# A change to a kernel

A Trainium2 kernel in raw Bass. Each change is traced through the code before it is run; then its result is given, and at the end why.

## The inputs

From the reference program:

~~~python
D_MODEL = 1024
BATCH = 1
SEQ = 256
DEPTH = 2
GRID_W = 64
CTX_LEN = 256
N_HEADS = 8
N_KV_HEADS = 2
HEAD_DIM = 64
GROUP = N_HEADS // N_KV_HEADS
ATTN_W = N_HEADS * HEAD_DIM
KV_W = N_KV_HEADS * HEAD_DIM
CONV_W = D_MODEL // 2
CONV_K = 3
WINDOW = 128
BLOCK = 128
D_FF = 2816
ROPE_THETA = 10000.0
EPS = 1e-6
N_MOD = 9
NEG_INF = -1e30
PROJ_SIZES = (ATTN_W, KV_W, KV_W, CONV_W, CONV_W, CONV_W, D_MODEL, D_MODEL)
PROJ_W = ATTN_W + 2 * KV_W + 3 * CONV_W + 2 * D_MODEL
kernel_name = 'hybrid_dit_gqa_sink_shortconv_macaron'
_drawn_inputs = setup_inputs
def setup_inputs(seed: int = 0) -> dict:
    key = jax.random.key(seed)
    ks = jax.random.split(key, 20)
    def nrm(k, shape, scale):
        return jax.random.normal(k, shape, jnp.float32) * scale
    return {
        'x': nrm(ks[0], (BATCH, SEQ, D_MODEL), 1.0),
        'c': nrm(ks[1], (BATCH, D_MODEL), 1.0),
        'ctx': nrm(ks[2], (BATCH, CTX_LEN, D_MODEL), 1.0),
        'c_ctx': nrm(ks[3], (D_MODEL,), 1.0),
        'w_ada': nrm(ks[4], (DEPTH, D_MODEL, N_MOD * D_MODEL), 0.5 * D_MODEL ** -0.5),
        'b_ada': nrm(ks[5], (DEPTH, N_MOD * D_MODEL), 0.02),
        'norm_w': 1.0 + nrm(ks[6], (DEPTH, 3, D_MODEL), 0.02),
        'ffn1_wi': nrm(ks[7], (DEPTH, D_MODEL, 2 * D_FF), D_MODEL ** -0.5),
        'ffn1_wo': nrm(ks[8], (DEPTH, D_FF, D_MODEL), D_FF ** -0.5),
        'w_in': nrm(ks[9], (DEPTH, D_MODEL, PROJ_W), D_MODEL ** -0.5),
        'conv_w': nrm(ks[10], (DEPTH, CONV_K, CONV_W), CONV_K ** -0.5),
        'sink': nrm(ks[11], (DEPTH, N_HEADS), 0.5),
        'w_oa': nrm(ks[12], (DEPTH, ATTN_W, D_MODEL), ATTN_W ** -0.5),
        'w_ob': nrm(ks[13], (DEPTH, CONV_W, D_MODEL), CONV_W ** -0.5),
        'w_out': nrm(ks[14], (DEPTH, D_MODEL, D_MODEL), D_MODEL ** -0.5),
        'ffn2_wi': nrm(ks[15], (DEPTH, D_MODEL, 2 * D_FF), D_MODEL ** -0.5),
        'ffn2_wo': nrm(ks[16], (DEPTH, D_FF, D_MODEL), D_FF ** -0.5),
        'final_norm_w': 1.0 + nrm(ks[17], (D_MODEL,), 0.02),
    }
def setup_inputs(seed=0):
    import zlib
    import numpy as np
    out = dict(_drawn_inputs(seed))
    spreads = {}
    factors = {'ctx': 3.357, 'norm_w': 4.582, 'sink': 8.0, 'final_norm_w': 2.88}
    for name, (base, spread) in spreads.items():
        noise = np.random.default_rng([zlib.crc32(name.encode()), seed]).standard_normal(out[name].shape)
        drawn = base * np.exp(spread * noise) if base else spread * noise
        out[name] = __import__('jax').numpy.asarray(drawn.astype(out[name].dtype))
    for name, factor in factors.items():
        out[name] = (out[name] * factor).astype(out[name].dtype)
    return out
~~~

## The kernel

This version passes the check below. Parts that the changes do not touch are left out, as marked.

~~~python
from contextlib import ExitStack
import numpy as np
import concourse.bass as bass
from concourse import mybir
P = 128
F32 = mybir.dt.float32
F32R = mybir.dt.float32r
ALU = mybir.AluOpType
ACT = mybir.ActivationFunctionType
AX_X = mybir.AxisListType.X
D = 1024
DC = D // P
SEQ = 256
CTX = 256
TOK = SEQ + CTX
DEPTH = 2
NMOD = 9
HEADS, KV_HEADS, HD = 8, 2, 64
# ... lines 19 to 24 left out
FC = DFF // P
GROUPS = FC // 2
# ... lines 27 to 32 left out
C0 = B0 + CONV_W
U0 = C0 + CONV_W
GA0 = U0 + CONV_W
GB0 = GA0 + D
RING = 4
PIECE = 8 * P
V_NORM, V_CONV, V_FIN, V_C = 0, 48, 72, 80
V_BADA = 96
NVEC = V_BADA + DEPTH * NMOD * DC
def shape_constants():
    d = np.arange(P) % HD
    t = np.arange(SEQ)
    pos = np.where((d < HD // 2)[:, None], (t // GRID_W)[None, :], (t % GRID_W)[None, :]).astype(np.float32)
    inv = (np.float32(10000.0) ** (-(d % (HD // 4)).astype(np.float32) / np.float32(HD // 4))).astype(np.float32)
    ang = (pos * inv[:, None]).astype(np.float32)
    rot = np.zeros((P, P))
    for i in range(P):
        if i % (HD // 2) < HD // 4:
            rot[i + HD // 4, i] = -1.0
        else:
            rot[i - HD // 4, i] = 1.0
    q, k = np.arange(P)[:, None], np.arange(P)[None, :]
    return np.concatenate([np.cos(ang), np.sin(ang), rot, np.eye(P), np.full((P, P), 1.0 / D),
                           np.where(k <= q, 0.0, NEG), np.where(k >= q, 0.0, NEG)], axis=1).astype(np.float32)
N_CONST = 2 * SEQ + 5 * P
# ... lines 58 to 63 stand in the diff
WI_P, WO_P, OA_P, OB_P, OUT_P = 4 * GROUPS, FC, CC, CC, DC
UNITS = ["kv", "q0", "q1", "c0", "u0", "b0", "c1", "u1", "b1"] + [f"g{i}" for i in range(8)]
PROJ_P = 2 * len(UNITS)
ACT_UNITS = [u for u, k in enumerate(UNITS) if k[0] in "qkcg"]
DVE_UNITS = [u for u, k in enumerate(UNITS) if k[0] in "ub"]
def piece_plan():
    first, n, ways = {}, 0, []
    for l in range(DEPTH):
        for name, count in (("wi1", WI_P), ("wo1", WO_P), ("proj", PROJ_P), ("oa", OA_P), ("ob", OB_P),
                            ("out", OUT_P), ("wi2", WI_P), ("wo2", WO_P)):
            first[name, l] = n
            ways += [4 if name == "proj" and j in (1, 3, 4, 5) else 2 if name == "oa" else 1 for j in range(count)]
            n += count
    at, loaded = [0] * RING, []
    for j, w in enumerate(ways):
        at[j % RING] += 16 * w
        loaded.append(at[j % RING])
    return first, loaded, n
FIRST, LOADED, PIECES = piece_plan()
ADA_BATCHES = ((0, "wi", 2, 4), (0, "wo", 6, 2), (1, "wi", 8, 4), (1, "wo", 12, 2), (2, "wi", 14, 4))
def ada_batch(f, which):
    return next((b for b, (g, w, _, _) in enumerate(ADA_BATCHES) if (g, w) == (f, which)), None)
QUARTERS = 4
def ada_before(b):
    return sum(count for _, _, _, count in ADA_BATCHES[:b])
def ada_ready(u):
    if u < 2:
        return QUARTERS
    return QUARTERS + 2 * (1 + next(b for b, (_, _, first, count) in enumerate(ADA_BATCHES) if first <= u < first + count))
HEAD0 = (8, 9)
PAIRS = 4
def bank_of(m):
    return (m + 4) % 8
def build(nc, x, c, ctx, c_ctx, w_ada, b_ada, norm_w, ffn1_wi, ffn1_wo, w_in, conv_w, sink, w_oa, w_ob, w_out,
          ffn2_wi, ffn2_wo, final_norm_w, consts, out):
    stack = ExitStack()
    with stack:
        def sb(name, shape, dt=F32):
            return stack.enter_context(nc.sbuf_tensor(name, shape, dt))
        def sem(name):
            return stack.enter_context(nc.semaphore(name))
        X = sb("X", [P, DC, TOK])
        with ExitStack() as r:
            r.enter_context(nc.sbuf_tensor("h_lead", [P, LEAD], F32))
            hH = r.enter_context(nc.sbuf_tensor("hH", [P, DC, TOK], F32R))
            hL = r.enter_context(nc.sbuf_tensor("hL", [P, DC, TOK], F32R))
# ... lines 110 to 134 left out
        with ExitStack() as r:
            acc = r.enter_context(nc.sbuf_tensor("acc", [P, 2, D], F32))
            with ExitStack() as s:
                GH = s.enter_context(nc.sbuf_tensor("GH", [P, FC, TOK], F32R))
# ... lines 139 to 142 left out
            with ExitStack() as s:
                s.enter_context(nc.sbuf_tensor("products_front", [P, FC - 6, TOK], F32))
# ... lines 145 to 147 left out
                s.enter_context(nc.sbuf_tensor("products_mid", [P, 1 + FC - 4, TOK], F32))
                adaC = s.enter_context(nc.sbuf_tensor("adaC", [P, 2, D], F32))
            with ExitStack() as s:
                s.enter_context(nc.sbuf_tensor("before_squares", [P, 36, TOK], F32))
                sqT = s.enter_context(nc.sbuf_tensor("sqT", [P, 4, TOK], F32))
            with ExitStack() as s:
                def mb(name, shape, dt=F32):
                    return s.enter_context(nc.sbuf_tensor(name, shape, dt))
                QS = mb("QS", [P, HEADS, TOK], F32R)
# ... lines 157 to 161 left out
                PT = mb("PT", [P, 4, TOK])
# ... lines 163 to 168 left out
            with ExitStack() as s:
# ... lines 170 to 172 left out
                s.enter_context(nc.sbuf_tensor("around_rows", [P, 9, P], F32))
# ... lines 174 to 177 left out
        by_pair = QS[:].rearrange("p (b r) t -> p b r t", r=2)
        OH, OL = by_pair[:, :, 0], by_pair[:, :, 1]
        ps = [stack.enter_context(nc.psum_tensor(f"ps{i}", [P, TOK], F32)) for i in range(4)]
        scored = stack.enter_context(nc.psum_tensor("scored", [P, 2, TOK], F32))
        turned = stack.enter_context(nc.psum_tensor("turned", [P, 2, TOK], F32))
# ... lines 183 to 253 left out
        def h_count(v, m, hf=None):
            hf = halves(T_NORM[v]) - 1 if hf is None else hf
            return DC * norm_half(v, 0) + h_order(v).index((m, hf)) + 1
        def h_of(v):
            return (nearH, nearL) if v == 4 else (hH, hL)
# ... lines 259 to 264 left out
        def h_span(v, hf):
            at = hf * SEQ + (SHORT_AT if T_NORM[v] == SEQ else 0)
# ... lines 267 to 277 left out
        def out_span(l, j):
            return slice(SEQ, TOK) if j == 2 else span(TOK if l == 0 else SEQ) if l else slice(0, SEQ)
        def chunk_halves(l, name):
            return 2 if name == "wo1" or (l == 0 and name in ("out", "wo2")) else 1
        def wait_chunk(eng, l, name, m, hf=0):
            names = ("wo1", "oa", "ob", "out", "wo2")
# ... lines 284 to 287 left out
            else:
                pieces = {"wo1": WO_P, "oa": OA_P, "ob": OB_P, "out": OUT_P, "wo2": WO_P}[name]
                eng.wait_ge(w_used, FIRST[name, l] + pieces)
# ... lines 291 to 308 left out
        blank = hL[:, DC - 1, TOK - P:TOK].bitcast(F32)
        block = stack.enter_context(nc.Block())
        @block.sync
        def _(sp):
# ... lines 313 to 315 left out
            def first_ada(q):
                for kk, dst in enumerate((ada0a[:], ada0b[:, 0:4]) if q < 2 else (ada0b[:, 4:8], xin[:])):
                    for j in range(2):
                        at, col = j * TOK + q % 2 * SEQ, j * D + q * SEQ
                        sp.dma_start(dst[:, :, at:at + SEQ],
                                     w_ada[0].rearrange("(k p) n -> p k n", p=P)[:, 4 * kk:4 * kk + 4, col:col + SEQ]
                                     ).then_inc(ada0_loaded[2 * q + kk], 16)
# ... lines 323 to 328 left out
            def load_columns(n0, j, src, kh, col, i=0):
                slot_free(n0, j, i)
                s = (n0 + j) % RING
                sp.dma_start(raw[:, s, :].rearrange("p (k n) -> p k n", k=4),
                             src.rearrange("(k p) n -> p k n", p=P)[:, 4 * kh:4 * kh + 4, bass.ds(col, 2 * P)]
# ... lines 334 to 338 left out
            def ffn_loads(l, name, wi, wo):
                n0 = FIRST["wi" + name, l]
                def group(i, half):
                    for j in range(2 * half, 2 * half + 2):
                        load_columns(n0, j, wi, half, i * (2 * P) + (j % 2) * DFF, i)
                group(0, 0)
# ... lines 345 to 348 left out
                group(0, 1)
# ... lines 350 to 354 left out
                with sp.Fori(1, GROUPS) as i:
                    group(i, 0)
                    group(i, 1)
                n0 = FIRST["wo" + name, l]
                with sp.Fori(0, FC // RING) as i:
# ... lines 360 to 363 left out
            for l in range(DEPTH):
                ffn_loads(l, "1", ffn1_wi[l], ffn1_wo[l])
                n0 = FIRST["proj", l]
                wv = w_in[l].rearrange("(k p) n -> p k n", p=P)
                for j in range(18):
                    u, kh = (j % 2, j // 2) if j < 4 else divmod(j, 2)
                    kind = UNITS[u]
                    i = int(kind[1]) if kind != "kv" else 0
                    if kind[0] == "q":
                        n = n0 + j
                        slot_free(n, 0)
                        dst = raw[:, n % RING, :].rearrange("p (k b r d) -> p k b r d", k=4, b=2, r=2)
                        for b in range(2):
                            for r in range(2):
                                col = Q0 + (2 * i + b + 4 * r) * HD
                                sp.dma_start(dst[:, :, b, r, :], wv[:, 4 * kh:4 * kh + 4, col:col + HD]
                                             ).then_inc(loaded[n % RING], 16)
                    else:
                        col = {"k": K0, "b": B0, "c": C0, "u": U0}[kind[0]] + 2 * P * i
                        load_columns(n0 + j, 0, w_in[l], kh, col)
                with sp.Fori(0, 4) as i:
                    for j in range(4):
                        load_columns(n0 + 18, j, w_in[l], j % 2, i * (4 * P) + (j // 2) * 2 * P + GA0, i)
                for b in range(4):
                    n = FIRST["oa", l] + b
# ... lines 389 to 392 left out
                for k in range(4):
                    load_rows(FIRST["ob", l], k, w_ob[l], k)
                for k in range(DC):
                    load_rows(FIRST["out", l], k, w_out[l], k)
# ... lines 397 to 405 left out
        def _(pool):
            def load_ada(b):
                f, which, first, count = ADA_BATCHES[b]
# ... lines 409 to 411 left out
                elif which == "wi":
                    pool.wait_ge(w_used, FIRST["wi" + name, f // 2])
                else:
                    pool.wait_ge(w_used, FIRST["wo" + name, f // 2])
                for u in range(count):
                    l, j = divmod(first + u, NMOD)
# ... lines 418 to 424 left out
                for hf in range(halves(T_NORM[v])):
                    q = norm_half(v, hf)
                    for i, (m, k) in enumerate(((0, 1), (2, 3), (0, 2)) + (((0, 4),) if beneath(v) else ())):
                        if i < 2:
                            pool.wait_ge(sq_done, DC * q + k + 1)
                        elif i == 2:
                            pool.wait_ge(sq_four, four_count(v, hf) + 2)
                        else:
                            pool.wait_ge(sq_four, four_count(v, hf) + 3)
                            pool.wait_ge(sq_pair, 2 * q + 1)
                        nc.gpsimd.tensor_tensor(squares[m][:, side(hf)], squares[m][:, side(hf)],
                                                squares[k][:, side(hf)], ALU.add).then_inc(sq_four, 1)
            for b in range(4):
                pool.wait_ge(sq_done, 2 * b + 2)
                nc.gpsimd.tensor_tensor(T[:, b, 0:SEQ], T[:, b, 0:SEQ], T[:, b, SEQ:TOK], ALU.add).then_inc(sq_four, 1)
            load_ada(0)
            load_ada(1)
            add_squares(1)
            add_squares(2)
            load_ada(2)
            load_ada(3)
            add_squares(3)
            load_ada(4)
            for v in range(4, 7):
                add_squares(v)
# ... lines 450 to 458 stand in the diff
                wait(pe, row_out, q)
                for k in range(DC):
                    if k % 4 == 0:
                        pe.wait_ge(ada0_loaded[2 * q + k // 4], 32)
                    for h in range(2):
                        g = 2 * (k % 2) + h
                        at = h * TOK + q % 2 * SEQ
                        last = mm(ps[5][32 * g:32 * g + 2, 0:SEQ], cact[:, :, k], ada0[8 * (q // 2) + k][:, at:at + SEQ],
                                  start=(k < 2), stop=(k >= DC - 2), skip_group_check=True)
                last.then_inc(ada_used, 1)
            def ada_turn(n):
                pe.wait_ge(row_out, n + 1)
                wait(pe, ada_out, n)
                for q in range(2):
                    last = nc.tensor.transpose(ps[6][:, q * P:(q + 1) * P], rowS[:, q * P:(q + 1) * P], ident)
                last.then_inc(ada_T, 1)
            def ada_spread_out(b):
                count = ADA_BATCHES[b][3]
                sums = (rowS[:, 0:2 * D // 32 * count] if ADA_BATCHES[b][1] == "wi" else
                        late_sums[:].rearrange("p u v c -> p (u v c)"))
                pe.wait_ge(sel_set, 1)
                pe.wait_ge(ada_folded, ada_before(b + 1))
                pe.wait_ge(ada_out, QUARTERS + 2 * b)
                for r in range(4):
                    last = mm(ps[6][32 * r:32 * r + 32, 0:2 * DC * count], sel[:],
# ... lines 484 to 488 left out
            def opening(n0, v, ts, mids={}, between=None, ahead={}):
                nh = halves(T_NORM[v])
                banks = lambda j: 2 * (j % 2)
                def weights(j, k, b):
                    return slice(k * 2 * P + b * P, k * 2 * P + (b + 1) * P)
                def chunk(js, kk, cols, rows, mid=None, first=None):
                    for j in js:
                        s = (n0 + j) % RING
                        if v == 0 and kk == 0:
                            pe.wait_ge(half_lo, j + 1)
                        if v == 0 and kk in (2, 4):
                            pe.wait_ge(lo_done, j + 1)
                        for b in range(2):
                            w = weights(j, kk % 4, b)
                            mm(ps[banks(j) + b][:, cols], wH[:, s, w], h_of(v)[0][:, kk, rows], start=(kk == 0 and cols.start == 0), stop=False,
                               skip_group_check=True)
                            if v == 0 and b == 1 and j == js[0] and first is not None:
                                first()
                            mm(ps[banks(j) + b][:, cols], wL[:, s, w], h_of(v)[0][:, kk, rows], start=False, stop=False,
                               skip_group_check=True)
                        if v > 0 and j == js[0] and first is not None:
                            first()
                    if mid is not None:
                        mid()
                    pe.wait_ge(h_lo, h_count(v, kk) if cols.stop - cols.start == TOK or kk >= 4 else h_count(v, kk, cols.start // SEQ))
                    for j in js:
                        s = (n0 + j) % RING
                        for b in range(2):
                            last = mm(ps[banks(j) + b][:, cols], wH[:, s, weights(j, kk % 4, b)], h_of(v)[1][:, kk, rows],
                                      start=False, stop=(kk == DC - 1), skip_group_check=True)
                    return last
                if v == 0:
                    for js, kks in (([0, 1], range(4)), ([2, 3], (4, 5)), ([2], (6, 7)), ([3], (6, 7))):
                        for kk in kks:
                            if kk in ahead:
                                ahead[kk]()
                            pe.wait_ge(h_hi, h_count(v, kk))
                            last = chunk(js, kk, slice(0, TOK), slice(0, TOK), first=mids.get(kk))
                        if kks[-1] in (3, 7):
                            last.then_inc(w_used, len(js))
                    return
                for hf in range(nh):
                    pe.wait_ge(x_ready, x_count(v, 4, nh - 1))
                    both = [j for j in (0, 1) if hf < halves(ts[j])]
                    pe.wait_ge(lo_done, n0 + both[-1] + 1)
                    for kk in range(4):
                        pe.wait_ge(h_hi, h_count(v, kk, hf))
                        last = chunk(both, kk, side(hf), h_span(v, hf), mids.get((hf, kk, "within")))
                    if hf == 0 and between is not None:
                        between()
                last.then_inc(w_used, 2)
                for kk in (4, 6):
                    for j in (2, 3):
                        t = ts[j - 2]
                        pe.wait_ge(lo_done, n0 + j + 1)
                        for k in (kk, kk + 1):
                            pe.wait_ge(h_hi, h_count(v, k))
# ... lines 546 to 552 stand in the diff
                for k in range(4):
                    kk = 4 * kh + k
# ... lines 555 to 563 stand in the diff
                    if bank_wait is not None:
                        bank_wait(m)
# ... lines 566 to 572 stand in the diff
            def last_rows(n0, k, ra, rb, t, v):
                pe.wait_ge(lo_done, n0 + k + 2)
                nh = halves(t)
                for hf in range(nh):
                    rows = span(t) if nh == 1 else side(hf)
                    for at, m in enumerate(TURN):
                        if hf == 1:
                            pe.wait_ge(x_ready, x_count(v, at, 0))
                        for kk in (k, k + 1):
                            s = (n0 + kk) % RING
                            ws = slice(m * P, (m + 1) * P)
                            last = triple(ps[bank_of(m)][:, side(hf)], wH[:, s, ws], wL[:, s, ws], ra[:, kk, rows],
                                          rb[:, kk, rows], False, kk == k + 1, False)
                        if at < DC - 1 or hf < nh - 1:
                            last.then_inc(acc_mm, 1)
                        if hf == 1 and at == 2:
                            mean_squares(v, 0)
                        if hf == 1 and at == 5:
                            spread_roots(v, 0)
                last.then_inc(w_used, 2)
                if v == 5:
                    pe.wait_ge(x_ready, x_count(v, 1))
                    single_sum(v, 0)
                    keep_busy(BUSY[0])
                    for m in (4, 6, 7):
# ... lines 598 to 608 left out
            def single_sum(v, m):
# ... lines 610 to 617 left out
                for tb in range(2):
                    last = mm(ps[4][:, tb * P:(tb + 1) * P], squares[m][:, tb * P:(tb + 1) * P], meanM,
# ... lines 620 to 633 left out
            def keep_busy(n):
                for _ in range(n):
                    mm(ps[0][:, 0:P], ident, cst[:, 0:P], start=True, stop=True, skip_group_check=True)
            def mean_squares(v, hf):
                q = norm_half(v, hf)
                wait(pe, x_ready, x_count(v, DC - 1 if hf else 0, halves(T_NORM[v]) - 1))
                for m in sum_tiles(v):
# ... lines 641 to 644 left out
                    for tb in range(2):
                        cs = slice(hf * SEQ + tb * P, hf * SEQ + (tb + 1) * P)
                        last = mm(ps[norm_bank(hf)][:, 2 * tb:2 * tb + 2], squares[m][:, cs], meanM[:, 0:2],
                                  start=(m == 0 and tb == 0), stop=(m == 6), skip_group_check=True)
                last.then_inc(mean_mm, 1)
            def mean_first(hf, b):
# ... lines 651 to 654 left out
                for tb in range(2):
                    at = hf * SEQ + tb * P
                    last = mm(ps[4][:, at:at + P], first_squares[hf][:, b, tb * P:(tb + 1) * P], meanM,
                              start=(hf == 0 and b == 0 and tb == 0), stop=(b == 3), skip_group_check=True)
                if (hf, b) == (1, 3):
                    last.then_inc(mean_mm, 2)
            def stir(n, bank=7):
                for _ in range(n):
                    mm(ps[bank][:, 0:P], blank, blank, start=True, stop=True, skip_group_check=True)
            def spread_roots(v, hf):
                pe.wait_ge(rms_inv, norm_half(v, hf) + 1 if v > 0 else 2)
                for tb in range(2):
                    last = nc.tensor.transpose(ps[norm_bank(hf)][:, tb * P:(tb + 1) * P],
                                               root[:, hf, 1, 2 * tb:2 * tb + 1].broadcast_to([P, P]), ident)
                last.then_inc(rms_row, 1)
            def second_norm(v):
                return {(0, 1, "within"): lambda: mean_squares(v, 1), (0, 2, "within"): lambda: spread_roots(v, 1)}
            def ffn(f, v):
                l, name = f // 2, "12"[f % 2]
                t = T_NORM[v]
                n0 = FIRST["wi" + name, l]
                def first_group():
                    if n0 > 0:
                        opening(n0, v, (t, t), second_norm(v) if halves(t) == 2 else {},
                                (lambda: ada_late(v)) if v == 3 else None)
# ... lines 680 to 697 stand in the diff
                        group(i)
                    group(GROUPS - 2, b)
                    group(GROUPS - 1)
                n0 = FIRST["wo" + name, l]
                if b is not None:
                    pe.wait_ge(ada_out, QUARTERS + 2 * (b + 1))
                def bank_wait(m):
                    if m == 4:
                        pe.wait_ge(a_out, 2 * GROUPS * (f + 1))
                    if m == 6:
                        pe.wait_ge(g_silu, 2 * GROUPS * (f + 1))
                pe.wait_ge(g_lo, 2 * GROUPS * (f + 1) - 2)
                for j in range(RING):
                    rows_piece(n0, j, j, GH, GL, t, j == 0, False, bank_wait=bank_wait if j == 0 else None)
                with pe.Fori(1, FC // RING) as i:
                    for j in range(RING):
                        rows_piece(n0, j, i * RING + j, GH, GL, t, False, False, i)
                pe.wait_ge(g_lo, 2 * GROUPS * (f + 1))
                last_rows(n0, FC - 2, GH, GL, t, v + 1)
            def rope(l, bi):
                pe.wait_ge(in_c, 48)
                o = (bi + 1) % 5
                pe.wait_ge(proj_act, 26 * l + (1 if bi == 4 else 3 + bi))
                if o >= 2:
                    pe.wait_ge(rope_done, 5 * l + o - 1)
                mm(ps[4 + o % 2][:, 0:SEQ], rotM, T[:, min(bi, 3), 0:SEQ], start=True, stop=True).then_inc(rope_mm, 1)
# ... lines 724 to 730 left out
            def scores(l, i):
# ... lines 732 to 739 left out
                for q in range(2 if j == 2 else 1):
                    qs = slice((j + q) * P, (j + q + 1) * P)
                    dst = slice(0, TOK) if j < 2 else slice(q * CTX, (q + 1) * CTX)
                    for n in range(2):
                        for r in range(2):
                            last = mm(scored[:, r, dst], QS[:, 2 * b + r, qs], KD[:, r, n, keys],
# ... lines 746 to 760 left out
            def weigh_values(l, i):
# ... lines 762 to 765 left out
                for kb in range(nk):
                    for r in range(2):
                        rows = slice(r * HD, (r + 1) * HD)
                        if j == 2:
                            src, dst = PT[:, 2 * r, kb * CTX:(kb + 1) * CTX], turned[rows, 0, 0:SEQ]
                        else:
                            src = PT[:, 2 * r:2 * r + 2, kb * P:(kb + 1) * P]
                            dst = turned[rows, 0, 0:SEQ].rearrange("p (t q) -> p t q", t=2)
                        last = mm(dst, VT32[:, (2 if j == 2 else 0) + kb, rows], src, start=(kb == 0),
                                  stop=(kb == nk - 1), skip_group_check=True)
                last.then_inc(pv_mm, 1)
            def mixers(l):
                v = 3 * l + 1
                t = TOK if l == 0 else SEQ
                n0 = FIRST["proj", l]
                opening(n0, v, (TOK, t), second_norm(v),
                        (lambda: ada_late(v)) if v == 1 else None)
                for h in range(4, PROJ_P):
                    u, kh = h // 2, h % 2
                    if h == 4:
                        if l == 0:
                            pe.wait_ge(ada_out, ada_ready(7))
                        rope(l, 4)
                    if h in (5, 7):
                        rope(l, h - 5)
                        rope(l, h - 4)
                    if h == 5:
                        for tb in range(4):
                            last = nc.tensor.transpose(ps[6][:, tb * P:(tb + 1) * P], V32[:, tb * P:(tb + 1) * P],
                                                       ident)
                        last.then_inc(v_T, 1)
                    i = due(l, h, 3)
                    if i is not None and i % tiles(l) > 0:
                        weigh_values(l, i)
                    i = due(l, h, 2)
                    if i is not None:
                        transpose_probs(l, i)
                    i = due(l, h, 0)
                    if i is not None:
                        scores(l, i)
                    if kh == 0:
                        unit_banks_free(l, u)
                    columns_piece(n0 + h, 0, 2 * (u % 2), kh, t, rows=h_of(3 * l + 1))
                def oa_bank(m):
                    if m == 0:
                        pe.wait_ge(o_lo, 8 if l == 0 else 12)
# ... lines 812 to 818 stand in the diff
                for k in range(4):
                    rows_piece(FIRST["ob", l] + k, 0, k, YH, YL, t, k == 0, k == 3, bank_wait=ob_bank if k == 0 else None)
                def out_bank(m):
                    pe.wait_ge(ob_out, 8 * l + m + 1)
                for k in range(DC - 2):
                    pe.wait_ge(m_lo, 8 * l + k + 1)
                    rows_piece(FIRST["out", l] + k, 0, k, hH, hL, t, k == 0, False,
                               bank_wait=out_bank if k == 0 else None)
                pe.wait_ge(m_lo, 8 * (l + 1))
                last_rows(FIRST["out", l], DC - 2, hH, hL, t, v + 1)
            pe.wait_ge(blank_set, 1)
            stir(12)
            pe.wait_ge(in_c, 16)
            for hf, came in enumerate((in_x, in_ctx)):
                pe.wait_ge(came, 16)
                for b in range(4):
                    wait(pe, x_ready, 4 * hf + b - 3)
                    for m in (2 * b, 2 * b + 1):
                        for tb in range(2):
                            last = nc.tensor.transpose(ps[b][:, (m % 2) * SEQ + tb * P:(m % 2) * SEQ + (tb + 1) * P],
                                                       xin[:, 2 * hf + tb, m * P:(m + 1) * P], ident)
                    last.then_inc(x_T, 1)
                    if hf == 1 and b > 0:
                        mean_first(0, b - 1)
                if hf == 0:
# ... lines 844 to 867 left out
        def _(act):
# ... lines 869 to 897 left out
            def norm_act(v, n0):
# ... lines 899 to 954 left out
                if n0 is None:
# ... lines 956 to 963 left out
            def silu_evac(f, t, i):
                static = isinstance(i, int)
                for b in range(2):
                    act.wait_ge(w_used, i * RING + (FIRST["wi" + "12"[f % 2], f // 2] + 4))
                    wait(act, g_lo, i * 2 + 2 * GROUPS * f)
                    av(T[:, 2 + b, 0:t], ps[2 + b][:, 0:t], ACT.Silu).then_inc(g_silu, 1)
                for b in range(2):
                    act.wait_ge(g_prod, i * 2 + (2 * GROUPS * f + b + 1))
                    if static:
                        dst = GH[:, 2 * i + b, span(t)]
                    else:
                        dst = GH[:, bass.ds(i * 2 + b, 1), span(t)].rearrange("p a t -> p (a t)")
                    av(dst, T[:, 2 + b, 0:t], ACT.Copy).then_inc(g_hi, 1)
            def ffn_act(f, v):
                l, name = f // 2, "12"[f % 2]
                t = T_NORM[v]
                n0 = FIRST["wi" + name, l]
# ... lines 981 to 985 left out
                def group(i):
                    hi(n0, 2, i)
                    hi(n0, 3, i)
                    silu_evac(f, t, i - 1)
                    hi(n0, 4, i)
                    hi(n0, 5, i)
                    value_evac(i)
# ... lines 993 to 995 left out
                group(1)
                with act.Fori(2, GROUPS - 1) as i:
                    group(i)
                i = GROUPS - 1
# ... lines 1000 to 1008 left out
                n0 = FIRST["wo" + name, l]
                with act.Fori(0, FC // RING) as i:
# ... lines 1011 to 1014 left out
            def mixers_act(l):
                t = TOK if l == 0 else SEQ
                n0 = FIRST["proj", l]
                a0 = 26 * l
                def probs(i):
# ... lines 1020 to 1022 left out
                    for r in range(2):
                        for q in range(nq):
                            cs = slice(0, TOK) if j < 2 else slice(q * CTX, (q + 1) * CTX)
                            c = r * nq + q
                            av(T[:, 2 * (i % 2) + r, cs], scored[:, r, cs], ACT.Exp, bias=stat[:, 1, c:c + 1], scale=SCALE,
# ... lines 1028 to 1036 left out
                def head_out(i):
                    b, j = divmod(i, tiles(l))
                    act.wait_ge(pv_mm, weighed_after(l, i))
                    av(OH[:, b, out_span(l, j)], turned[:, 0, 0:SEQ], ACT.Copy).then_inc(o_hi, 1)
                def unit_evac(u):
                    kind = UNITS[u]
                    act.wait_ge(w_used, n0 + (3 if u == 0 else 2 * u + 2))
                    banks = [ps[2 * (u % 2) + b] for b in range(2)]
                    if kind == "kv":
                        av(T[:, 3, :], banks[0][:], ACT.Copy).then_inc(proj_act, 1)
                        av(V32[:], banks[1][:], ACT.Copy).then_inc(proj_act, 1)
                    elif kind[0] == "q":
                        for b in range(2):
# ... lines 1050 to 1052 left out
                            av(T[:, bi, 0:t], banks[b][:, 0:t], ACT.Copy).then_inc(proj_act, 1)
                    elif kind[0] == "c":
                        if kind == "c1":
                            act.wait_ge(y_lo, 4 * l + 2)
                        for b in range(2):
                            av(cC[:, b, 0:t], banks[b][:, 0:t], ACT.Copy).then_inc(proj_act, 1)
                    else:
# ... lines 1060 to 1063 left out
                        for b in range(2):
                            av(G[:, 2 * (i % 4) + b, 0:t], banks[b][:, 0:t], ACT.Tanh, scale=0.5
                               ).then_inc(proj_act, 1)
                def conv_high(pair):
                    for b in range(2):
                        act.wait_ge(proj_dve, 8 * l + 2 * DVE_UNITS.index(5 + 3 * pair) + b + 1)
                        av(YH[:, 2 * pair + b, span(t)], cY[:, b, 0:t], ACT.Copy).then_inc(y_hi, 1)
# ... lines 1071 to 1073 left out
                for h in range(3, PROJ_P + 1):
# ... lines 1075 to 1079 left out
                    if i is not None and i % tiles(l) > 0:
                        head_out(i)
                    i = due(l, h, 2)
                    if i is not None:
                        turned_probs(i)
                    i = due(l, h, 0)
                    if i is not None:
# ... lines 1087 to 1100 left out
                    if h in (5, 7):
                        for bi in (h - 5, h - 4):
                            act.wait_ge(rope_done, 5 * l + bi + 2)
                            for r in range(2):
                                last = av(QS[own(r), 2 * bi + r, 0:t], T[own(r), bi, 0:t], ACT.Copy)
# ... lines 1106 to 1110 left out
                for n in range(FIRST["oa", l] + 3, FIRST["out", l] + 2):
                    hi(n)
                for m in range(DC):
                    act.wait_ge(ob_sum, 8 * l + m + 1)
                    av(hH[:, m, span(t)], GB[:, m, 0:t], ACT.Copy).then_inc(m_hi, 1)
                    if m in (0, 3):
                        hi(FIRST["out", l] + 2 + m // 3)
                if l == 1:
                    root_table()
                for n in range(FIRST["out", l] + 4, FIRST["out", l] + DC + 2):
# ... lines 1121 to 1129 left out
            norm_act(0, FIRST["wi1", 0])
            for l in range(DEPTH):
                ffn_act(2 * l, 3 * l)
                norm_act(3 * l + 1, FIRST["proj", l])
                mixers_act(l)
                norm_act(3 * l + 2, FIRST["wi2", l])
                ffn_act(2 * l + 1, 3 * l + 2)
                norm_act(3 * l + 3, FIRST["wi1", 1] if l == 0 else None)
        @block.vector
        def _(dve):
# ... lines 1140 to 1163 left out
            def ada_evac(q):
                dve.wait_ge(ada_T, q + 1)
                dst = mod[:, 0:2, 2 * q:2 * q + 2]
# ... lines 1167 to 1169 left out
                tt(dst, part[:, :, :, 0, 0:2], bias, ALU.add).then_inc(ada_part, 1)
                dve.wait_ge(ada_part, q + 1)
                tt(dst, part[:, :, :, 1, 0:2], dst, ALU.add).then_inc(ada_out, 1)
            def batch_evac(b):
                _, _, first, count = ADA_BATCHES[b]
                dve.wait_ge(ada_spread, b + 1)
                part = ps[6][:, 0:2 * DC * count].rearrange("p (u v k) -> p v u k", u=count, v=2)
                at = V_BADA + DC * first
                bias = VT[:, at:at + DC * count].rearrange("p (u k) -> p u k", u=count)
                for v in range(2):
                    tt(mod[:, first:first + count, :, v], part[:, v], bias, ALU.add).then_inc(ada_out, 1)
            def ada_tile(dst, src, n, folded):
# ... lines 1182 to 1185 left out
                for v in range(2):
                    if k == 0:
                        ts(dst[:, v, :], src, cact[:, v, k:k + 1], None, ALU.mult).then_inc(acc_step, 1)
                    else:
                        dve.wait_ge(acc_step, 2 * n - 1 + v)
                        stt(dst[:, v, :], src, cact[:, v, k:k + 1], dst[:, v, :], ALU.mult, ALU.add).then_inc(acc_step, 1)
            def fold(src, dst, n):
                dve.wait_ge(acc_step, 2 * DC * (n + 1))
                nc.vector.tensor_reduce(dst, src[:].rearrange("p v (c i) -> p (v c) i", i=32), AX_X, ALU.add,
# ... lines 1195 to 1214 left out
            def gate(r, i, hf):
# ... lines 1216 to 1218 left out
                stt(X[:, m, side(hf)], ps[bank_of(m)][:, side(hf)], gateH[:, m, hf:hf + 1], X[:, m, side(hf)],
# ... lines 1220 to 1226 left out
            def norm_dve(v, n0):
# ... lines 1228 to 1309 left out
                if n0 is None:
# ... lines 1311 to 1323 left out
            def scale_vector(v, need=None, ks=slice(0, DC)):
                mi = 9 * (v // 3) + 3 * (v % 3)
                dve.wait_ge(ada_out, ada_ready(mi + 1) if need is None else need)
# ... lines 1327 to 1336 left out
            def product(f, t, i):
                for b in range(2):
                    dve.wait_ge(g_silu, i * 2 + (2 * GROUPS * f + b + 1))
                    dve.wait_ge(a_out, i * 2 + (2 * GROUPS * f + b + 1))
                    tt(T[:, 2 + b, 0:t], T[:, 2 + b, 0:t], T[:, b, 0:t], ALU.mult).then_inc(g_prod, 1)
                for b in range(2):
                    dve.wait_ge(g_hi, i * 2 + (2 * GROUPS * f + b + 1))
                    if isinstance(i, int):
                        high, low = GH[:, 2 * i + b, span(t)], GL[:, 2 * i + b, span(t)]
                    else:
                        high = GH[:, bass.ds(i * 2 + b, 1), span(t)].rearrange("p a t -> p (a t)")
                        low = GL[:, bass.ds(i * 2 + b, 1), span(t)].rearrange("p a t -> p (a t)")
                    tt(low, T[:, 2 + b, 0:t], high.bitcast(F32), ALU.subtract).then_inc(g_lo, 1)
            def ffn_dve(f, v):
                l, name = f // 2, "12"[f % 2]
                t = T_NORM[v]
                n0 = FIRST["wi" + name, l]
                b = ada_batch(f, "wi")
                def tile(j):
                    if j is not None:
                        ada_tile(acc, ada_wi[j % 4], DC * ada_before(b) + j, ada_before(b) + j // DC)
                def group(i, j=None):
                    lo(n0, 2, i)
                    tile(j)
                    lo(n0, 3, i)
                    tile(None if j is None else j + 1)
                    product(f, t, i - 1)
                    lo(n0, 4, i)
                    tile(None if j is None else j + 2)
                    lo(n0, 5, i)
                    tile(None if j is None else j + 3)
# ... lines 1368 to 1372 left out
                if b is None:
                    with dve.Fori(1, GROUPS - 1) as i:
                        group(i)
                else:
                    for u in range(4):
                        group(2 * u + 1, DC * u)
                        group(2 * u + 2, DC * u + 4)
                        fold(acc, rowS[:, 2 * D // 32 * u:2 * D // 32 * (u + 1)], ada_before(b) + u)
                    group(GROUPS - 2)
                i = GROUPS - 1
# ... lines 1383 to 1385 left out
                if b is not None:
# ... lines 1387 to 1390 left out
                n0 = FIRST["wo" + name, l]
                b = ada_batch(f, "wo")
                if b is None:
                    with dve.Fori(0, FC // RING) as i:
# ... lines 1395 to 1406 left out
            def rope_dve(l, bis):
# ... lines 1408 to 1416 left out
                for bi in bis:
                    dve.wait_ge(q_hi, 5 * l + (bi + 1) % 5 + 1)
                    for r in range(2):
                        if bi < 4:
                            last = tt(QS[own(1 - r), 2 * bi + r, 0:t], T[own(r), bi, 0:t],
                                      QS[own(r), 2 * bi + r, 0:t].bitcast(F32), ALU.subtract)
# ... lines 1423 to 1425 left out
            def conv_taps(l, pair):
                segs = 2 if l == 0 else 1
                for k in range(CONV_K):
                    for b in range(2):
                        tap = VT[:, V_CONV + (l * CONV_K + k) * CC + 2 * pair + b:][:, 0:1]
                        src = cU[:, b, 0:segs, k:k + SEQ]
                        dst = cY[:, b, 0:segs * SEQ].rearrange("p (s t) -> p s t", s=segs)
                        if k == 0:
                            mark(ts(dst, src, tap, None, ALU.mult))
                        else:
                            mark(stt(dst, src, tap, dst, ALU.mult, ALU.add))
                    settle()
            def y_low(l, pair, t):
                for b in range(2):
                    dve.wait_ge(y_hi, 4 * l + 2 * pair + b + 1)
                    tt(YL[:, 2 * pair + b, span(t)], cY[:, b, 0:t], YH[:, 2 * pair + b, span(t)].bitcast(F32),
                       ALU.subtract).then_inc(y_lo, 1)
            def mixers_dve(l):
                t = TOK if l == 0 else SEQ
                segs = t // SEQ
                n0 = FIRST["proj", l]
# ... lines 1447 to 1452 left out
                def unit_evac(u):
                    kind = UNITS[u]
                    dve.wait_ge(w_used, n0 + 2 * u + 2)
                    banks = [ps[2 * (u % 2) + b] for b in range(2)]
                    if kind[0] == "u":
                        dve.wait_ge(proj_act, 26 * l + 2 * ACT_UNITS.index(u - 1) + 2)
                        for b in range(2):
                            tt(cU[:, b, 0:segs, 1:SEQ + 1], banks[b][:, 0:t].rearrange("p (s t) -> p s t", s=segs),
                               cC[:, b, 0:t].rearrange("p (s t) -> p s t", s=segs), ALU.mult).then_inc(proj_dve, 1)
                    else:
                        for b in range(2):
                            w = cY[:, b, 0:t]
                            tt(w, banks[b][:, 0:t], w, ALU.mult).then_inc(proj_dve, 1)
                def per_head(columns, b):
                    return columns[:].rearrange("p (l r b) -> p l b r", l=DEPTH, r=2)[:, l, b]
                def maxima(i):
                    b, j = divmod(i, tiles(l))
                    dve.wait_ge(s_mm, step_count(l, i))
                    if j < 2:
                        edge, cs = ((mask0, slice(P, 2 * P)), (mask1, slice(0, P)))[j]
                        mark(tt(scored[:, :, cs], scored[:, :, cs], edge.unsqueeze(1).broadcast_to([P, 2, P]), ALU.add))
# ... lines 1474 to 1485 left out
                def normalise(i):
# ... lines 1487 to 1492 left out
                    for r in range(2):
                        for q in range(nq):
                            cs = slice(0, TOK) if nq == 1 else slice(q * CTX, (q + 1) * CTX)
                            c = r * nq + q
                            ins = ts(T[:, 2 * (i % 2) + r, cs], T[:, 2 * (i % 2) + r, cs], stat[:, 5, c:c + 1], None, ALU.mult)
# ... lines 1498 to 1501 left out
                def head_out(i):
# ... lines 1503 to 1505 left out
                    tt(OL[:, b, at], turned[:, 0, 0:SEQ], OH[:, b, at].bitcast(F32), ALU.subtract).then_inc(o_lo, 1)
                lo(n0 + 4)
                lo(n0 + 5)
                for h in range(3, PROJ_P):
# ... lines 1510 to 1514 left out
                    if i is not None:
                        normalise(i)
                    i = due(l, h, 3)
                    if i is not None and i % tiles(l) > 0:
                        head_out(i)
                    i = due(l, h, 0)
                    if i is not None:
                        maxima(i)
                    i = due(l, h, 2)
                    if i is not None:
# ... lines 1525 to 1534 left out
                for n in range(FIRST["oa", l] + 3, FIRST["oa", l] + 6):
                    lo(n)
                for m in range(DC):
                    wait_chunk(dve, l, "oa", m)
                    stt(GA[:, m, 0:t], GA[:, m, 0:t], 1.0, ps[bank_of(m)][:, 0:t], ALU.add, ALU.mult
                        ).then_inc(oa_out, 1)
                for n in range(FIRST["ob", l] + 2, FIRST["ob", l] + 6):
                    lo(n)
                dve.wait_ge(oa_out, 8 * (l + 1))
                def branch_gate(m):
                    wait_chunk(dve, l, "ob", m)
                    stt(GB[:, m, 0:t], GB[:, m, 0:t], 1.0, ps[bank_of(m)][:, 0:t], ALU.add, ALU.mult
# ... lines 1547 to 1550 left out
                def branch_low(m):
                    dve.wait_ge(m_hi, 8 * l + m + 1)
                    tt(hL[:, m, span(t)], GB[:, m, 0:t], hH[:, m, span(t)].bitcast(F32),
# ... lines 1554 to 1561 left out
                lo(FIRST["out", l] + 2)
                branch_sum(1)
                for m in range(1, DC):
# ... lines 1565 to 1567 left out
                    if m == 3:
                        lo(FIRST["out", l] + 3)
                for n in range(FIRST["out", l] + 4, FIRST["out", l] + DC + (2 if l == 0 else 1)):
# ... lines 1571 to 1581 left out
            norm_dve(0, FIRST["wi1", 0])
            for l in range(DEPTH):
                ffn_dve(2 * l, 3 * l)
                norm_dve(3 * l + 1, FIRST["proj", l])
                mixers_dve(l)
                norm_dve(3 * l + 2, FIRST["wi2", l])
                ffn_dve(2 * l + 1, 3 * l + 2)
                if l == 0:
                    norm_dve(3, FIRST["wi1", 1])
# ... lines 1591 to 1607 left out
~~~

## The check

Each version is built for the chip and then run in the instruction-level simulator with its race detector on. The run must end, and the outputs must be finite and agree with the reference within bounds. A version can fail by a data race, a semaphore race, a deadlock, NaN or inf, wrong values, a read of memory that it has not written, or a refusal by the build. The simulator fills memory that was never written with NaN and refuses most reads of bytes that still belong to an earlier tile.

## Change 1, to the kernel above

~~~diff
--- before.py
+++ after.py
@@ -58,6 +58,7 @@
 N_SOON = 2 * SEQ + P
 SHORT_AT = 112
 LEAD = 16
+WIDE = 504
 def span(t):
     at = SHORT_AT if t == SEQ else 0
     return slice(at, at + t)
@@ -450,9 +451,10 @@
         @block.tensor
         def _(pe):
             mm = nc.tensor.matmul
-            def triple(dst, wa, wb, ra, rb, start, stop, group_check=True):
+            def triple(dst, wa, wb, ra, rb, start, stop, group_check=True, wide=None):
                 kw = {} if group_check else {"skip_group_check": True}
-                mm(dst, wa, ra, start=start, stop=False, **kw)
+                first, moving = (dst, ra) if wide is None else wide
+                mm(first, wa, moving, start=start, stop=False, **kw)
                 mm(dst, wa, rb, start=False, stop=False, **kw)
                 return mm(dst, wb, ra, start=False, stop=stop, **kw)
             def ada_sums(q):
@@ -546,7 +548,10 @@
                             last = chunk([j], k, slice(0, t), span(t) if nh == 1 else slice(0, t))
                         if kk == 6:
                             last.then_inc(w_used, 1)
-            def columns_piece(n0, j, banks, kh, t, i=0, cs=None, rows=(hH, hL)):
+            def wide_first(bank, rows):
+                return (ps[bank][:, 0:WIDE],
+                        rows[:].rearrange("p a t -> p (a t)")[:, SHORT_AT:SHORT_AT + WIDE])
+            def columns_piece(n0, j, banks, kh, t, i=0, cs=None, rows=(hH, hL), wide=False):
                 cs = slice(0, t) if cs is None else cs
                 s = (n0 + j) % RING
                 pe.wait_ge(lo_done, i * 4 + (n0 + j + 1))
@@ -555,9 +560,10 @@
                     ws = [slice(k * 2 * P + b * P, k * 2 * P + (b + 1) * P) for b in range(2)]
                     for b, w in enumerate(ws):
                         last = triple(ps[banks + b][:, 0:t], wH[:, s, w], wL[:, s, w], rows[0][:, kk, cs], rows[1][:, kk, cs],
-                                      kk == 0, kk == DC - 1, False)
+                                      kk == 0, kk == DC - 1, False,
+                                      wide_first(banks, rows[0]) if wide and (kk, b) == (0, 0) else None)
                 last.then_inc(w_used, 1)
-            def rows_piece(n0, j, k, ra, rb, t, start, stop, i=0, bank_wait=None):
+            def rows_piece(n0, j, k, ra, rb, t, start, stop, i=0, bank_wait=None, wide=None):
                 s = (n0 + j) % RING
                 pe.wait_ge(lo_done, i * 4 + (n0 + j + 1))
                 for m in range(DC):
@@ -566,7 +572,7 @@
                     last = triple(ps[bank_of(m)][:, 0:t], wH[:, s, m * P:(m + 1) * P], wL[:, s, m * P:(m + 1) * P],
                                   ra[:, bass.ds(k, 1), span(t)].rearrange("p a t -> p (a t)") if not isinstance(k, int) else ra[:, k, span(t)],
                                   rb[:, bass.ds(k, 1), span(t)].rearrange("p a t -> p (a t)") if not isinstance(k, int) else rb[:, k, span(t)],
-                                  start, stop, False)
+                                  start, stop, False, wide_first(bank_of(0), wide) if wide is not None and m == 0 else None)
                     if stop and m < DC - 1:
                         last.then_inc(acc_mm, 1)
                 last.then_inc(w_used, 1)
@@ -680,18 +686,20 @@
                         return
                     opening(n0, v, (t, t), {1: lambda: ada_turn(1), 3: lambda: ada_turn(2), 5: lambda: ada_turn(3)},
                             None, {1: lambda: ada_sums(1), 3: lambda: ada_sums(2), 5: lambda: ada_sums(3)})
-                def group(i, batch=None):
+                def group(i, batch=None, wide=False):
                     pe.wait_ge(a_out, i * 2 + 2 * GROUPS * f)
                     for j in range(4):
                         if j == 1:
                             pe.wait_ge(g_silu, i * 2 + 2 * GROUPS * f)
-                        columns_piece(n0, j, 2 * (j % 2), j // 2, t, i, span(t))
+                        columns_piece(n0, j, 2 * (j % 2), j // 2, t, i, span(t), wide=wide and j == 0)
                         if batch is not None and j == 1:
                             ada_spread_out(batch)
                 b = ada_batch(f, "wi")
                 first_group()
                 if b is None:
-                    with pe.Fori(1, GROUPS) as i:
+                    if v == 5:
+                        group(1, wide=True)
+                    with pe.Fori(2 if v == 5 else 1, GROUPS) as i:
                         group(i)
                 else:
                     for i in range(1, GROUPS - 2):
@@ -812,7 +820,8 @@
                     if m == 4:
                         pe.wait_ge(proj_act, 26 * (l + 1))
                 for k in range(4):
-                    rows_piece(FIRST["oa", l] + k, 0, k, OH, OL, t, k == 0, k == 3, bank_wait=oa_bank if k == 0 else None)
+                    rows_piece(FIRST["oa", l] + k, 0, k, OH, OL, t, k == 0, k == 3, bank_wait=oa_bank if k == 0 else None,
+                               wide=QS if l == 1 and k == 0 else None)
                 def ob_bank(m):
                     pe.wait_ge(oa_out, 8 * l + m + 1)
                 pe.wait_ge(y_lo, 4 * (l + 1))
~~~

### Trace

1. The hunks, in order.
   - Constant `WIDE = 504`.
   - `triple` gains `wide`, an optional (destination, moving operand) pair for its first matmul only. The second and third matmuls are unchanged.
   - `wide_first(bank, rows)` builds `ps[bank][:, 0:504]` and flat columns 112:616 of `rows`.
   - `columns_piece` uses the pair only at (kk, b) == (0, 0).
   - `rows_piece` uses it only at m == 0, on `bank_of(0)`, with the `wide` tensor.
   - `ffn`: for v == 5, `group(1, wide=True)` is peeled and the loop becomes `Fori(2, GROUPS)`. Only j == 0 is wide, on ps[0] with hH.
   - `mixers`: the oa piece k = 0 for l == 1 gets `wide=QS`, on ps[4].
   - No semaphore or allocation changes.

2. Are the useful columns the same? In ffn v = 5, f = 3 and l = 1. The short layout applies if `T_NORM[5]` is SEQ; its definition is left out. Layer 1 after attention uses `t = TOK if l == 0 else SEQ`, and `last_rows(..., t, v + 1)` with `nh == 1` and `if v == 5: ... single_sum(v, 0)` fits SEQ. Then `span(256)` = 112:368. The old first operand is hH[:, 0, 112:368] into ps[0][:, 0:256]. The new operand starts at flat 112, so output column c takes flat column 112 + c. For c = 0..255 that is the identical data. The extra outputs 256..503 take flat 368..615, which is chunk 0 columns 368:512 and chunk 1 columns 0:104. The stationary operand `wa` is the same.

3. Legality. 504 fp32 outputs are 2016 bytes, inside the 2 KiB bank. The Trainium skill's TensorE page gives a moving maximum of 512. hH is `[P, DC, TOK]` and QS is `[P, HEADS, TOK]`, both F32R and contiguous, so "p a t -> p (a t)" merges to a unit step and 616 lies inside the 4096 columns. Partitions come from dim 0 only. `wa` and the moving operand keep the same dtype.

4. Accumulation bits, ps[0]. The wide matmul has start=(kk == 0) = True. By the skill's PSUM page, it clears the bits of the whole bank, then overwrites and sets bits for its columns. The next matmuls, `mm(dst, wa, rb, start=False...)`, add on 0:256 where the bits are set, which is right. Columns 256:504 keep unused products with bits set. Does a later matmul without start land there? Group 2 starts with start=True and clears the whole bank. The wo phase uses `j == 0` as start for every bank, including ps[0]. `keep_busy` uses start=True. Closed. The flag `skip_group_check` travels in `kw` to the wide matmul too.

5. Who else uses ps[0][:, 256:504] during group 1? `group` waits `a_out >= 2 + 66 = 68` with GROUPS = 11 and f = 3. That is the same wait that frees banks 0 and 1 from group 0. A bank conflict could only come from an access that would already hit the same bank. Evacuations of group 1 read `[:, 0:t]`, after w_used. The second product group on this bank, j = 2, adds only into 0:t. Closed.

6. Peeled trip. The old `Fori(1, 11)` makes trips 1..10. The new code makes static 1, then 2..10, the same ten. For trip 1: `lo_done >= 4 + n0 + j + 1`, a_out 68, g_silu 68. These equal the symbolic forms at i = 1. `span(t)` and `ws` do not depend on i. `w_used` is incremented four times per trip as before, so ACT, DVE and SP counts hold.

7. Who wrote hH[:, 0, 368:512] and hH[:, 1, 0:104]? Norm 5 writes only the short span, and `branch_low`/`m_hi` write `span(t)`. So these bytes are from earlier. `h_of(v)` gives hH for v = 3, and ffn 2 runs with t = T_NORM[3]. The `opening` call there has `second_norm(v) if halves(t) == 2`, and the mixer after it opens on TOK keys, so v = 3 fills all 512 columns. Earlier norms 0 and 1 filled them as well. These norms wrote them under the name hH; for v = 4 `h_of(v)` gives nearH. PE waited on h_hi for those chunks before its own layer 1 ffn1 reads, so the old writes are ordered. The aliases of this region sit in lines 110 to 134, which are left out. An alias written since (an adaLN weight load, for instance) would leave finite values that go only to unused columns. Whether such an alias is being written during group 1 of f = 3 is not visible. ADA_BATCHES holds no batch with f = 3, and the printed norm, silu and product writes do not touch h there. No printed line opposes the read.

8. The oa piece. `OH = by_pair[:, :, 0]`, so OH[:, 0] is QS[:, 0], and `ra[:, 0, span(256)]` is QS[:, 0, 112:368]. The wide operand begins at the same flat 112, so columns 0:256 agree. The extra columns are QS[:, 0, 368:512] and QS[:, 1, 0:104].

9. QS[:, 1, 0:104]. Head 1 is bi = 0, r = 1. ACT writes `QS[own(r), 2 * bi + r, 0:t]` and DVE writes `QS[own(1 - r), 2 * bi + r, 0:t]`. Together these cover both partition halves of 0:256 in layer 1. PE reads the same bytes in `scores`, so their ordering before PE is already needed. The later OL output goes to `out_span(1, j)` = 112:368, which does not meet 0:104. PE also waits `o_lo >= 12` before m = 0. Closed.

10. QS[:, 0, 368:512]. In layer 1 queries fill only 0:256 and outputs 112:368. GH and QS are both the first tensor after `acc` in their stacks, so GH[:, 0] lies on QS[:, 0]. ffn 2 of layer 1 wrote GH[:, 0, 0:512] by ACT; PE waited g_lo before reading them. So the bytes are initialised, finite and ordered. Could `products_front` or `before_squares` touch them? Those are placeholders; the tensors used follow at 16 and 36 rows. Is the read of bytes last written as GH a fault? The values reach only ps[4][:, 256:504]. Aliasing by nested stacks is explicit here, and after the last allocation no new tensor takes these bytes. Whether the simulator attributes bytes by name is not shown; this stays a residual risk.

11. ps[4][:, 256:504] in layer 1. ps[4]'s definition is left out. If it is part of `scored`, ACT's Exp and DVE's maxima read it up to column 512. The last o_lo follows pv_mm, which follows the probabilities and therefore the Exp. `oa_bank(0)` waits that o_lo before the wide matmul. The rope matmuls on ps[4] are on PE itself. oa evacuation reads `[:, 0:t]`; ob's k = 0 has start=True and clears the bank again. Closed.

12. Later writers over the wide operand: GH of f = 3 overwrites QS in columns 112:368. Its first writes follow w_used counts of later PE work. The PSUM page says matmuls complete in program order, so those counts cover the wide read. hH is next overwritten after f = 3, if at all.

13. Could stale magnitudes give inf? The operands are normed activations or FFN products, finite and moderate, and their sums are read by nobody.

14. Weighing. The useful columns are identical, and the semaphore and trip counts are unchanged. The riskiest new access is QS[:, 0, 368:512] in layer 1, closed by the full-width GH write `GH[:, bass.ds(i * 2 + b, 1), span(t)]` and PE's g_lo wait. The remaining doubt is a hidden alias of hH. The forecast is that the version passes.

Verdict before the run: it passes the check (chance of passing: 79 in 100).

### Result

The version read memory that it had not written, or went out of bounds.

~~~text
RuntimeError: Attempt to read data for sbuf tensor QS (id: 46) accessed memory that's potentially conflicting with
  - GH (line 139, 
~~~

## Trying a fix

Step 10 named this access as its residual risk. The message's QS (id 46) is the widened `oa` operand, and GH (line 139) last owned QS[:, 0, 368:512]; the rest is cut. The extra columns need current bytes: OH[:, 1] has them, and chunk 1 likewise replaces step 7's stale hH columns.

~~~diff
--- before.py
+++ after.py
@@ -59,5 +59,5 @@
 SHORT_AT = 112
 LEAD = 16
-WIDE = 504
+WIDE = 2 * SEQ
 def span(t):
     at = SHORT_AT if t == SEQ else 0
@@ -550,6 +550,6 @@
                             last.then_inc(w_used, 1)
             def wide_first(bank, rows):
-                return (ps[bank][:, 0:WIDE],
-                        rows[:].rearrange("p a t -> p (a t)")[:, SHORT_AT:SHORT_AT + WIDE])
+                return (ps[bank][:, 0:WIDE].rearrange("p (a t) -> p a t", a=2),
+                        rows[:, 0:2, span(SEQ)])
             def columns_piece(n0, j, banks, kh, t, i=0, cs=None, rows=(hH, hL), wide=False):
                 cs = slice(0, t) if cs is None else cs
@@ -822,5 +822,5 @@
                 for k in range(4):
                     rows_piece(FIRST["oa", l] + k, 0, k, OH, OL, t, k == 0, k == 3, bank_wait=oa_bank if k == 0 else None,
-                               wide=QS if l == 1 and k == 0 else None)
+                               wide=OH if l == 1 and k == 0 else None)
                 def ob_bank(m):
                     pe.wait_ge(oa_out, 8 * l + m + 1)
~~~

Both wide reads now take columns 112:368 of chunks 0 and 1. For `oa` these are OH outputs covered by `o_lo` 12; for `ffn` they are normed chunks that the opening already waited for. Chunk 0 still lands in columns 0:256. The output grows to 512 columns, exactly one bank. The three-dimensional operands resemble those of `weigh_values`, though with F32R. Their acceptance, and the left-out definition of `ps[4]`, are the remaining risks; passing is likely. Chance of passing: 87 in 100.

The patched version passed the check.

The run confirms the pair of written rows for both wide operands; the patched version was not run on a chip. The patch cures the fault that the check reports, since the stale columns of QS are no longer read, and adds no wait; no value that the kernel uses changes by it. It keeps both wide matmuls and gives up only the flat 504-column run. That hH's old columns were stale is a guess at left-out lines 110 to 134.

## Why change 1 failed

The rule that decides is the check's: it refuses most reads of bytes that still belong to an earlier tile, this matmul operand's among them, whether or not the result is used. Before the change the first matmul of the piece took `ra[:, k, span(t)]`, which is columns 112:368 in layer 1, and the head outputs write just those.

Only the checker objects. The GH values are ordered before PE by its `g_lo` waits and reach only ps[4] columns 256:400. The printed readers take `0:t`, and by the PSUM page of the Trainium skill the start of the next group clears the bank's bits.

The trace in hindsight. Step 10 found the exact bytes and their last writer: "So the bytes are initialised, finite and ordered." It then asked whether that was a fault and left it as "a residual risk", on the ground that "after the last allocation no new tensor takes these bytes". The stated check turns on whose data the bytes hold, not on allocation order.

Step 14 repeated the error by offering the GH write as the line that closes the access. The line quoted there is also the wrong one: it is the loop form, and ACT's loop `act.Fori(2, GROUPS - 1)` calls `silu_evac(f, t, i - 1)`, so it writes only rows 2 and up. Row 0 comes from the static form, `GH[:, 2 * i + b, span(t)]`, in the peeled `group(1)`.

The printed `0:t` in the QS writes, `out_span` and the two sibling stacks pointed to the fault before the run, although some lines around the QS writes are left out. Steps 8 and 9 rightly split the range and cleared the row 1 part. The counts in steps 5 and 6 (66, 68, ten trips) hold. The hH doubt in step 7 was not what the message names. The patched version's hH operand keeps to columns 112:368 of two rows, so it no longer reads the columns in doubt.

To carry over. When an operand is widened over a buffer that shares bytes with another named tensor, check that every added column was last written under the name being read; a finite, ordered value left by the other tensor does not satisfy this check, even if the result is unused.
